# A change to a kernel

A Trainium2 kernel in Tile. Each change is traced through the code before it is run; then its result is given, and at the end why.

## The inputs

From the reference program:

~~~python
D_MODEL = 1024
BATCH = 1
SEQ = 1024
DEPTH = 2
N_A_LAYERS = DEPTH // 2
N_B_LAYERS = DEPTH - N_A_LAYERS
HG_HEADS = 8
HG_DIM = D_MODEL // HG_HEADS
HG_CHUNK = 32
SW_Q_HEADS = 16
SW_KV_HEADS = 4
SW_HEAD_DIM = D_MODEL // SW_Q_HEADS
SW_GROUP = SW_Q_HEADS // SW_KV_HEADS
SW_WINDOW = 128
REL_BUCKETS = 32
REL_MAX_DIST = 128
FFN_DIM = 2816
CONV_WIDTH = 3
ALPHA = (2.0 * DEPTH) ** 0.25
BETA = (8.0 * DEPTH) ** -0.25
LN_EPS = 1e-5
RMS_EPS = 1e-6
kernel_name = "yoco_hgrn2_swa_sink_convffn"
_drawn_inputs = setup_inputs
def setup_inputs(seed: int = 0) -> dict:
    key = jax.random.key(seed)
    ks = jax.random.split(key, 24)
    D, F = D_MODEL, FFN_DIM
    kv_dim = SW_KV_HEADS * SW_HEAD_DIM
    nrm = jax.random.normal
    x = nrm(ks[0], (BATCH, SEQ, D), jnp.float32)
    hgrn_w_in = nrm(ks[1], (N_A_LAYERS, D, 4 * D), jnp.float32) * D ** -0.5
    hgrn_w_in = hgrn_w_in.at[..., 2 * D:3 * D].multiply(BETA)
    hgrn_lb_logits = nrm(ks[2], (N_A_LAYERS + 1, D), jnp.float32) * 0.5
    hgrn_gnorm_w = 1.0 + 0.02 * nrm(ks[3], (N_A_LAYERS, HG_DIM), jnp.float32)
    hgrn_w_out = nrm(ks[4], (N_A_LAYERS, D, D), jnp.float32) * D ** -0.5 * BETA
    swa_w_q = nrm(ks[5], (N_B_LAYERS, D, D), jnp.float32) * D ** -0.5
    swa_sinks = nrm(ks[6], (N_B_LAYERS, SW_Q_HEADS), jnp.float32) * 0.5
    swa_w_out = nrm(ks[7], (N_B_LAYERS, D, D), jnp.float32) * D ** -0.5 * BETA
    shared_w_kv = nrm(ks[8], (D, 2 * kv_dim), jnp.float32) * D ** -0.5
    shared_w_kv = shared_w_kv.at[:, kv_dim:].multiply(BETA)
    rel_bias = nrm(ks[9], (REL_BUCKETS, SW_Q_HEADS), jnp.float32) * 0.5
    ffn_w_in = nrm(ks[10], (DEPTH, D, 2 * F), jnp.float32) * D ** -0.5 * BETA
    ffn_conv_w = nrm(ks[11], (DEPTH, CONV_WIDTH, 2 * F), jnp.float32) * CONV_WIDTH ** -0.5
    ffn_conv_b = nrm(ks[12], (DEPTH, 2 * F), jnp.float32) * 0.02
    ffn_w_out = nrm(ks[13], (DEPTH, F, D), jnp.float32) * F ** -0.5 * BETA
    ln_mix_g = 1.0 + 0.02 * nrm(ks[14], (DEPTH, D), jnp.float32)
    ln_mix_b = 0.02 * nrm(ks[15], (DEPTH, D), jnp.float32)
    ln_ffn_g = 1.0 + 0.02 * nrm(ks[16], (DEPTH, D), jnp.float32)
    ln_ffn_b = 0.02 * nrm(ks[17], (DEPTH, D), jnp.float32)
    return {"x": x, "hgrn_w_in": hgrn_w_in, "hgrn_lb_logits": hgrn_lb_logits,
            "hgrn_gnorm_w": hgrn_gnorm_w, "hgrn_w_out": hgrn_w_out,
            "swa_w_q": swa_w_q, "swa_sinks": swa_sinks, "swa_w_out": swa_w_out,
            "shared_w_kv": shared_w_kv, "rel_bias": rel_bias,
            "ffn_w_in": ffn_w_in, "ffn_conv_w": ffn_conv_w, "ffn_conv_b": ffn_conv_b,
            "ffn_w_out": ffn_w_out, "ln_mix_g": ln_mix_g, "ln_mix_b": ln_mix_b,
            "ln_ffn_g": ln_ffn_g, "ln_ffn_b": ln_ffn_b}
def setup_inputs(seed=0):
    import zlib
    import numpy as np
    out = dict(_drawn_inputs(seed))
    spreads = {}
    factors = {'hgrn_lb_logits': 4.483,
     'hgrn_gnorm_w': 25.717,
     'swa_sinks': 37.944,
     'rel_bias': 4.733,
     'ffn_conv_b': 8.0}
    for name, (base, spread) in spreads.items():
        noise = np.random.default_rng([zlib.crc32(name.encode()), seed]).standard_normal(out[name].shape)
        drawn = base * np.exp(spread * noise) if base else spread * noise
        out[name] = __import__('jax').numpy.asarray(drawn.astype(out[name].dtype))
    for name, factor in factors.items():
        out[name] = (out[name] * factor).astype(out[name].dtype)
    return out
~~~

## The kernel

This version passes the check below. Parts that the changes do not touch are left out, as marked.

~~~python
from contextlib import ExitStack, nullcontext
import numpy as np
import concourse.bass as bass
import concourse.tile as tile
from concourse import mybir
from concourse._compat import with_exitstack
from concourse.masks import make_identity
F32 = mybir.dt.float32
F32R = mybir.dt.float32r
U8 = mybir.dt.uint8
AF = mybir.ActivationFunctionType
ALU = mybir.AluOpType
P = 128
S = 1024
D = 1024
NB = S // P
KC = D // P
BL = 32
NH = 8
FF = 2816
NF = FF // P
ALPHA = float(4.0 ** 0.25)
# ... lines 23 to 43 left out
class Order:
    def __init__(self):
        self.t = 0.0
        self.chains = []
    def spawn(self, gen, delay=0.0):
        task = [self.t + delay, gen]
        self.chains.append(task)
        return task
    def step(self, task):
        try:
            wait = next(task[1])
            task[0] = self.t + wait
        except StopIteration:
            task[1] = None
            self.chains.remove(task)
    def tick(self):
        for task in sorted(self.chains, key=lambda k: k[0]):
# ... lines 61 to 63 left out
        for task in tasks:
# ... lines 65 to 67 left out
def trunk(ctx: ExitStack, tc: tile.TileContext, a: dict, out: bass.AP):
    nc = tc.nc
    PS = bass.MemoryType.PSUM
    od = Order()
    EN = mybir.EngineType
    cp = ctx.enter_context(tc.tile_pool(name="cp", bufs=1))
    sm = ctx.enter_context(tc.tile_pool(name="sm", bufs=2))
# ... lines 75 to 77 left out
    drp = ctx.enter_context(tc.tile_pool(name="drp", bufs=1, space=bass.MemoryType.DRAM))
    cp.tile([P, 224], F32, name="pad0")
    T = cp.tile([P, 2, KC, S], F32R, name="T")
    HL = cp.tile([P, 12 * 1024], F32R, name="HL")
    ident = cp.tile([P, P], F32, name="ident")
    nhalf = cp.tile([P, 1], F32, name="nhalf")
    par = cp.tile([P, 81], F32, name="par")
# ... lines 85 to 91 stand in the diff
    rbd = drp.tile([16, 2 * P], F32, name="rbd")
    lmd = drp.tile([2, 2, D], F32, name="lmd")
    bsd = [drp.tile([P, FF // 256, 2, D], F32, name=f"bsd{l}") for l in range(2)]
    def psmm():
        return mmp.tile([P, 512], F32, name="psmm")
    def psax():
        return axp.tile([P, 1024], F32, name="psax")
    def urgent():
        return tc.high_priority(offset=300)
# ... lines 101 to 110 left out
        for view, src in loads(raw):
# ... lines 112 to 119 left out
    def split_into(hl, raw, eng=None):
# ... lines 121 to 128 left out
    def col_unit(w, c0, eng=None):
        wv = w.rearrange("(kc p) c -> p kc c", p=P)
        hl = unit(lambda r: [(r.rearrange("p (k c) -> p k c", k=KC), wv[:, :, c0:c0 + P])], eng)
        return hl.rearrange("p h (k c) -> p h k c", k=KC)
    def mm3(ps, st, mv, start, stop, n=512, group=True):
        free = dict(skip_group_check=not group)
        nc.tensor.matmul(ps, st(0), mv(0), start=start, stop=False, **free)
# ... lines 136 to 141 stand in the diff
    def tr(ps, src):
        nc.tensor.transpose(ps, src, ident)
        od.t += 0.109
    def proj_T(hl, half, ps):
# ... lines 146 to 155 left out
    def split(hi, lo, src, eng=None):
        nc.scalar.copy(hi, src)
        return low_part(lo, src, hi, eng)
    def split_scaled(hi, lo, src, scale):
        nc.scalar.activation(hi, src, AF.Copy, scale=scale)
        nc.vector.scalar_tensor_tensor(lo, src, scale, hi.bitcast(F32), op0=ALU.mult, op1=ALU.subtract)
    half_stats = {}
    def ln_half(tb, i):
        if tb not in half_stats:
            half_stats[tb] = sm.tile([P, 2, 6], F32, name="st", bufs=8)
        nc.vector.bn_stats(half_stats[tb][:, i, :], Y[:, tb, i * 512:(i + 1) * 512])
    def ln_stats(tb):
        st = half_stats.pop(tb)
        mv = sm.tile([P, 2], F32, name="mv")
# ... lines 170 to 176 left out
        ps = psax()
        for kc in range(KC):
            tr(ps[:, kc * P:(kc + 1) * P], Y[:, tb, kc * P:(kc + 1) * P])
        ts = slice(tb * P, (tb + 1) * P)
        split(T[:, 0, :, ts], T[:, 1, :, ts], ps.rearrange("p (k t) -> p k t", k=KC))
    def ln_by_rows(tb, rows, dst, n=1):
        y = Y[:, tb, :]
        mv, rs = ln_stats(tb)
        parts = [slice(h * D // n, (h + 1) * D // n) for h in range(n)]
        for hs in parts:
            nc.vector.scalar_tensor_tensor(y[:, hs], y[:, hs], mv[:, 0:1], rows[0][:, hs],
                                           op0=ALU.subtract, op1=ALU.mult)
        for hs in parts:
# ... lines 190 to 197 left out
        ts = slice(t0 * P, t1 * P)
# ... lines 199 to 202 left out
    def out_unit(rows, u, eng=None):
        hl = unit(out_loads(rows, 0, (2 * u, 2 * u + 1)), eng)
# ... lines 205 to 208 left out
        first = ring["raw"]
# ... lines 210 to 216 left out
    def out_part(ps, us, tb, kcs, first=0, last=KC - 1):
        for kc in kcs:
            mm3(ps, lambda j: T[:, j, kc, tb * P:(tb + 1) * P], lambda j: us[kc][:, j, :], kc == first, kc == last)
            od.tick()
    def out_proj(us, begun, raws, rows, resid, ff, ln):
        tasks, late = [], []
        for tb in range(NB):
            nc.sync.dma_start(Y[:, tb, :], resid(tb))
        ff.row_loads()
        for tb, ps in enumerate(begun):
# ... lines 227 to 252 left out
    sub, add = ALU.subtract, ALU.add
    tt = nc.vector.tensor_tensor
# ... lines 255 to 257 left out
    class Up:
        def __init__(self, l, pool, rx):
            self.l, self.rx = l, rx
            self.wv = a["ffn_w_in"][l].rearrange("(kc p) c -> p kc c", p=P)
            first = pool.tile([P, 2, 2, 4, 512], F32R, name="TX")
            self.pair = first
            self.TX = [first[:, 0], first[:, 1], pool.tile([P, 2, 4, 512], F32R, name="TZ")]
            self.W, self.raw, self.pieces, self.turned = {}, {}, 0, set()
            self.lows, self.ahead, self.sums = [], None, list(range(FF // 128))
# ... lines 267 to 338 left out
        def weight_steps(self, fc):
            blocks, r1, r2 = self.raw.pop(fc)
            b11, b21, b12, b22 = r1[:, 0], r1[:, 1], r2[:, 0], r2[:, 1]
# ... lines 342 to 345 left out
            tt(b12, b22, b12, op=sub)
            tt(b22, b22, b11, op=sub)
            tt(b21, b21, b22, op=sub)
            yield
# ... lines 350 to 374 stand in the diff
                      3: lambda j, k: TX[1][:, j, k, :], 4: lambda j, k: T[:, j, 4 + k, 512:],
                      5: lambda j, k: T[:, j, k, 512:], 6: lambda j, k: TX[0][:, j, k, :],
# ... lines 377 to 385 left out
        def chained(self, p, fc, banks):
            A, B, M = [banks.get(i) for i in (1, 2, 5)]
            C = Y[:, 2 * (fc % 2):2 * (fc % 2) + 2, :]
            C11, C21, C12, C22 = C[:, 0, :512], C[:, 0, 512:], C[:, 1, :512], C[:, 1, 512:]
            self.product(p, fc, {2: B, 5: M, 3: M}.get(p, A), first=p in (1, 2, 5), group=p == 2)
            ahead, lows = self.ahead, self.lows
            if p == 3:
                tt(C12, C12, M, op=add)
                self.second = self.convolve(3, fc, C)
                if fc + 2 < NF:
                    self.ahead = ahead = self.weight_steps(fc + 2)
# ... lines 397 to 425 stand in the diff
            elif p == 1:
                nc.scalar.copy(C11, A)
                next(self.silu)
                next(self.silu, None)
        def begun(self, p, fc, ps, banks):
            C = Y[:, 2 * (fc % 2):2 * (fc % 2) + 2, :]
            C11, C21, C12, C22 = C[:, 0, :512], C[:, 0, 512:], C[:, 1, :512], C[:, 1, 512:]
# ... lines 433 to 443 left out
        def collect(self, p, fc, ps):
            C = Y[:, 2 * (fc % 2):2 * (fc % 2) + 2, :]
# ... lines 446 to 461 left out
        def convolve(self, p, fc, C):
# ... lines 463 to 468 left out
            for sh in (1, 2):
                nc.vector.scalar_tensor_tensor(c[:, sh:], u[:, :S - sh], cwt[:, l, 2 - sh, ci:ci + 1],
                                               c[:, sh:], op0=ALU.mult, op1=ALU.add)
            yield
            if part == 0:
# ... lines 474 to 480 stand in the diff
            ax = [tiles[i % 2][:, i // 2 * 512:(i // 2 + 1) * 512] for i in range(4)]
            for (p, fc), ps in zip([(p, fc) for p in (4, 5) for fc in range(2)], ax):
# ... lines 483 to 506 left out
            for p, fc in todo:
# ... lines 508 to 516 left out
                elif fc == 2 or fc == 3 and p == 1:
                    own = held[fc].get({6: 1, 7: 1, 4: 1, 3: 5}.get(p, p))
                    self.product(p, fc, own, first=p in (1, 2, 5), group=p == 2)
                    self.begun(p, fc, own, held[fc])
                    if p == 3:
# ... lines 522 to 528 stand in the diff
                if fc == NF - 1 and p in (5, 2, 4):
                    down.ahead.append(down.operands(0, len(down.ahead)))
            for _ in self.second:
                pass
    class Down:
        H = NF // 2
        ORDER = [1, 2, 5, 6, 7, 3, 4]
        def __init__(self, l, raw):
# ... lines 537 to 543 stand in the diff
            self.raw = self.raw[:3 - n] + [pool.tile([P, 1024], F32, name="rd")] + self.raw[3 - n:]
        def block_a(self, dst, k, ar, ac):
            nc.sync.dma_start(dst, gd[:, ac * self.H + k, ar * 512:(ar + 1) * 512])
# ... lines 547 to 552 left out
        def operands(self, i, k):
# ... lines 554 to 592 left out
            else:
                hl = T[:, (j - 7) // 4, (j - 7) % 4 * 2:(j - 7) % 4 * 2 + 2, :]
            hl = hl.rearrange("p h (b n) -> p h b n", b=2)
            split(hl[:, 0], hl[:, 1], x)
            return hl
# ... lines 598 to 610 stand in the diff
                task = ln(tb if p == 3 else tb + 4, self)
# ... lines 612 to 651 stand in the diff
    x = a["x"][0]
# ... lines 653 to 658 stand in the diff
                                    w_iv[:, 4 * u:4 * u + 4, 2 * D + h * P:2 * D + (h + 2) * P])])
        def one_load(h, g):
# ... lines 661 to 667 stand in the diff
            ps = psmm()
            proj_tok(us, tp, ps)
            return nc.scalar.copy(VT[0][:, :, 2 * tp:2 * tp + 2].rearrange("p e t c -> p t e c"),
# ... lines 671 to 673 left out
        one = hp.tile([P, P], F32, name="one")
        nc.gpsimd.memset(one, 1.0)
        A = hp.tile([P, NB, P], F32, name="A")
        nc.gpsimd.memset(A, 0.0)
        Ab = hp.tile([P, NB, BL], F32, name="Ab")
        nc.gpsimd.memset(Ab, 0.0)
# ... lines 680 to 686 stand in the diff
            def x_load(tb):
                nc.sync.dma_start(X[:, tb, :], x[tb * P:(tb + 1) * P, :])
            def x_block(tb):
                ps = psax()
                for kc in range(KC):
                    tr(ps[:, kc * P:(kc + 1) * P], X[:, tb, kc * P:(kc + 1) * P])
# ... lines 693 to 699 stand in the diff
            def x_pair(tb):
# ... lines 701 to 705 left out
            mf = hp.tile([P, 7 * BL + P], F32, name="fg")
            with tc.manual_schedule(engines={EN.PE, EN.SP, EN.Activation, EN.DVE}):
# ... lines 708 to 726 left out
                us = [hl.rearrange("p h (k c) -> p h k c", k=4)]
                x_block(0)
# ... lines 729 to 734 stand in the diff
                for tb in range(4, 6):
                    x_load(tb)
                rawf = one_load(0, 1)
                for tb in range(6, NB):
# ... lines 739 to 767 left out
        def conv_params():
            yield 290.0
            crs = []
            for l in range(2):
                for k in range(2):
                    cr = hp.tile([88, P], F32, name="cr", bufs=4)
                    for j in range(2):
                        q = 2 * k + j
                        src = a["ffn_conv_w"][l, q] if q < 3 else a["ffn_conv_b"][l]
                        nc.sync.dma_start(cr[44 * j:44 * (j + 1), :], src.rearrange("(c p) -> c p", p=P))
                    crs.append((l, k, cr))
            rb = hp.tile([32, 16], F32, name="rb")
            nc.sync.dma_start(rb, a["rel_bias"])
# ... lines 781 to 795 stand in the diff
        pools = {3: ExitStack(), 6: ExitStack()}
        SX = {}
        for p in (3, 6):
            SX[p] = pools[p].enter_context(tc.tile_pool(name=f"sx{p}", bufs=1, side="right", reuse_waits="tile")).tile(
                [P, 2, 4, 512], F32R, name=f"sx{p}")
        SX[7] = HL[:, :4096].rearrange("p (h k n) -> p h k n", h=2, k=4)
        blocks = lambda t: t.rearrange("p (k t) -> p k t", k=KC)
        for tb in range(4):
# ... lines 804 to 811 stand in the diff
            split(SX[3][:, 0, :, ts], SX[3][:, 1, :, ts], a12)
            split(SX[7][:, 0, :, ts], SX[7][:, 1, :, ts], a21)
        ring8 = HL[:, 4096:].rearrange("p (s h n) -> p s h n", s=8, h=2)
        pairs = [("fq", 1), ("g", 1), ("fq", 2), ("v", 2), ("fq", 3), ("g", 3), ("fq", 4), ("v", 4), ("fq", 5),
# ... lines 816 to 894 left out
        bank = {}
# ... lines 896 to 899 left out
        dest = {}
        H0, H1 = slice(0, 512), slice(512, 1024)
        def product(n, p):
            kind, h = pairs[n]
            if p == 1:
                bank[n] = {1: psmm()}
                if kind == "fq":
# ... lines 907 to 913 stand in the diff
                    dest[n] = [VT[h // 2][:, i].rearrange("p a b -> p (a b)") for i in range(2)]
            if p in (2, 5):
                bank[n][p] = psmm()
# ... lines 917 to 927 left out
            M = bank[n].get(5)
# ... lines 929 to 947 left out
                        state["kp"] = hp.tile([P, S], F32, name="kp")
# ... lines 949 to 958 left out
            if p == (3 if n < N - 1 else 4):
                if kind == "fq":
                    weights["out"][h] = D1, D0, state["kp"]
                    state["projected"] = h
                    if state["done"] == h - 1:
                        od.step(chain)
                elif kind == "v":
# ... lines 966 to 980 stand in the diff
                rv = r.rearrange("p (c b t) -> p c b t", b=P // BL, t=n)
# ... lines 982 to 999 left out
            def put(ps, m):
                pv = ps.rearrange("p (c t) -> p c t", c=NB)
                for b in range(P // (2 * m)):
# ... lines 1003 to 1008 stand in the diff
                q, k, Tm, off = level
                nq, nk = into or (q, k)
                view = lambda t, u: t.rearrange("p (b u m) -> p b u m", u=2, m=m)[:, :, u, :]
                tv = Tm[:, off:off + 2 * nb].rearrange("p (b u) -> p b u", u=2)
# ... lines 1013 to 1019 stand in the diff
                        nc.scalar.copy(view(nk, 1), view(k, 1))
                noff = 0 if i == 0 else off + 2 * nb
                last = nc.vector.tensor_tensor(tot[:, noff:noff + nb], tv[:, :, 0], tv[:, :, 1], op=ALU.mult)
# ... lines 1023 to 1041 stand in the diff
            column_sums(sums0, r0, 32)
            column_sums(sums1, r1, 16)
            column_sums(sums2, r2.rearrange("p j b u -> p (j b u)"), 16)
# ... lines 1045 to 1049 left out
            for j in range(2):
                dst = Ab.rearrange("p c (b u) -> p c b u", u=4)[:, :, :, 2:]
                place(dst, 2 + j, sums2[:, j * P:(j + 1) * P].rearrange("p (c b u) -> p c b u", c=NB, u=2), fours)
# ... lines 1053 to 1059 stand in the diff
            update(4)
            update(5, (qp, kp))
            place(Ab, 5, part(ps[:, :256]))
            place(Ab, 6, part(ps[:, 512:768]))
# ... lines 1064 to 1103 stand in the diff
                if c:
                    mm32(ps[:, cs], qp[:, cs], St[:, c, :], start=False)
            og = hp.tile([P, NB, P], F32, name="og")
            ss = sm.tile([P, NB], F32, name="ss")
            pv = ps.rearrange("p (c t) -> p c t", c=NB)
            for c in range(NB):
                nc.scalar.activation(og[:, c, :], pv[:, c, :], AF.Square, accum_out=ss[:, c:c + 1])
            nc.gpsimd.tensor_scalar(ss, ss, 1.0 / P, RMS_EPS, op0=ALU.mult, op1=ALU.add)
# ... lines 1112 to 1119 stand in the diff
                                                                   op0=ALU.mult, op1=ALU.mult)
            if h < NH - 1:
                gated(GT[h], slice(0, S))
# ... lines 1123 to 1125 left out
            else:
                for t in range(0, NB, 2):
                    ts = slice(t * P, (t + 2) * P)
# ... lines 1129 to 1132 left out
        rows1 = lambda k: [(0, P, wo[k * P:(k + 1) * P, :])]
        out_us = []
# ... lines 1135 to 1145 stand in the diff
            ts = (H0, H1)[half]
            ps = psmm()
            proj_T(w0[kind], half, ps)
            if kind == "f":
                forget(first[0], ts, ps, 0)
# ... lines 1151 to 1157 stand in the diff
            load_second(0)
            begin("f", 1)
# ... lines 1160 to 1163 left out
            for tb in range(4, NB):
                ts = slice(tb * P, (tb + 1) * P)
# ... lines 1166 to 1180 left out
            for n, p in seq[:-3]:
# ... lines 1182 to 1188 left out
                elif (n, p) == (N - 1, 6):
                    pools[6].close()
                    again = tc.tile_pool(name="ra", bufs=1, side="right", reuse_waits="tile")
                    RA = pools[6].enter_context(again).tile([P, 4, S], F32, name="RA")
                    for j in range(2):
                        nc.sync.dma_start(RA[:, 2 * j:2 * j + 2, :], hod[:, 2 * j:2 * j + 2, :])
                elif (n, p) == (N - 1, 7):
# ... lines 1196 to 1216 stand in the diff
                    b = place[N, (1, 1, 1, 1, (2, 0)[half])[min(k, 4)]]
                    mm3(ps, lambda j: ring8[:, b, j, k % 4 * P:k % 4 * P + P],
                        lambda j: T[:, j, k, half * 512:(half + 1) * 512], k == 0, k == KC - 1)
# ... lines 1220 to 1239 stand in the diff
            begun.append(ps[:, (tb - 4) * 512:(tb - 3) * 512])
            out_part(begun[tb], us, tb, range(KC - 1))
        od.finish([chain])
        pools[6].close()
        pools[3].close()
    Y = ctx.enter_context(tc.tile_pool(name="yp", bufs=1, side="right", reuse_waits="tile")).tile(
        [P, 8, D], F32, name="Y")
    def ffn(l, begun, us, late, rows, resid, end_rows, ln):
        with tc.tile_pool(name=f"t{l}", bufs=1, reuse_waits="tile") as pool:
            tail["R"] = pool.tile([P, 3, 1024], F32R, name="HT")
            raws, parts = late
            down = Down(l, raws)
            with tc.tile_pool(name=f"u{l}", bufs=1, reuse_waits="tile") as pu:
                up = Up(l, pu, raws)
# ... lines 1254 to 1260 stand in the diff
        return ln_mid(tb)
    lns = ffn(0, begun, us, late, rows1, lambda tb: x[tb * P:(tb + 1) * P, :],
              (a["ln_ffn_g"][0], a["ln_ffn_b"][0]), ln_next)
    with tc.tile_pool(name="at", bufs=1, reuse_waits="tile") as at:
# ... lines 1265 to 1269 left out
        at.tile([P, 112], F32, name="pad")
# ... lines 1271 to 1404 left out
        begun = []
# ... lines 1406 to 1524 left out
        ln_by_rows(tb, [down.free_rows(j) for j in range(2)], out[0, tb * P:(tb + 1) * P, :], 2 if tb == NB - 1 else 1)
# ... lines 1526 to 1545 left out
~~~

## The check

Each version is built for the chip and then run in the instruction-level simulator with its race detector on. The run must end, and the outputs must be finite and agree with the reference within bounds. A version can fail by a data race, a semaphore race, a deadlock, NaN or inf, wrong values, a read of memory that it has not written, or a refusal by the build. The simulator fills memory that was never written with NaN and refuses most reads of bytes that still belong to an earlier tile. Tile gives a tile its slot at its first write; tiles of one tag take their slots in the order in which the code first writes them, while other ready work may be reordered; a deadlock over slots is found when the kernel is built.

## Change 1, to the kernel above

~~~diff
--- before.py
+++ after.py
@@ -85,7 +85,8 @@
     cwt = cp.tile([P, 2, 4, 2 * NF], F32, name="cwt")
     lbt = cp.tile([P, 2, NH], F32, name="lbt")
     msk = cp.tile([P, 7 * BL + P], U8, name="msk")
-    cp.tile([P, 120], F32, name="pad1")
+    cp.tile([P, 119], F32, name="pad1")
+    relay = cp.tile([P, 1], F32, name="relay")[:1]
     h2d = drp.tile([P, 8, D], F32, name="h2d")
     ynd = drp.tile([P, 8, D], F32, name="ynd")
     gd = drp.tile([P, NF, S], F32, name="gd")
@@ -136,6 +137,44 @@
         nc.tensor.matmul(ps, st(0), mv(1), start=False, stop=False, **free)
         nc.tensor.matmul(ps, st(1), mv(0), start=False, stop=stop, **free)
         od.t += 3 * n / 2365.0
+    class Rows:
+        LAG = 16
+        def __init__(self):
+            self.queue, self.count = [], 0
+            self.owner = {}
+        def half(self, g, ps, key, st, mv, i, j, start, stop):
+            r = slice(64 * g, 64 * g + 64)
+            made = nc.tensor.matmul(ps, st(i)[r], mv(j)[r], start=start, stop=stop, skip_group_check=True)
+            was = self.owner.get(key)
+            if was is not None and was[0] != g:
+                self.after(made, self.after(nc.gpsimd.memset(relay, 0.0), was[1]))
+            self.owner[key] = g, made
+        def after(self, ins, before):
+            tc.add_manual_dep(ins.ins, before.ins.name,
+                              mybir.DependencyInfo(mybir.DependencyClass.Sync, mybir.DependencyReason.DATA),
+                              reason="rows")
+            return ins
+        def upper(self, now):
+            while self.queue and (now is None or self.queue[0][0] <= now):
+                _, args, after = self.queue.pop(0)
+                if args:
+                    self.half(1, *args)
+                if after:
+                    after()
+                if args:
+                    break
+        def mm3(self, ps, key, st, mv, start, stop):
+            for n, (i, j) in enumerate(((0, 0), (0, 1), (1, 0))):
+                self.half(0, ps, key, st, mv, i, j, start and n == 0, False)
+                self.queue.append((self.count + self.LAG, (ps, key, st, mv, i, j, False, stop and n == 2), None))
+                self.upper(self.count)
+                self.count += 1
+            od.t += 3 * 512 / 2390.0
+        def then(self, f):
+            self.queue.append((self.queue[-1][0], None, f))
+        def flush(self):
+            while self.queue:
+                self.upper(None)
     def mm32(ps, lhsT, rhs, start=True, stop=True, cost=0.218, **kw):
         nc.tensor.matmul(ps, lhsT, rhs, start=start, stop=stop, **kw)
         od.t += cost
@@ -350,25 +389,22 @@
             split(blocks(1, 0), blocks(1, 1), r1, self.lows)
             yield
             split(blocks(2, 0), blocks(2, 1), r2, self.lows if fc else None)
-        def down_load(self):
-            if not self.sums:
-                return
-            i, q = divmod(self.sums[0], 2)
-            self.own = Y[:, 6, :].rearrange("p (k b n) -> p k b n", k=2, b=2)
-            for k in range(2):
-                row = (k * (FF // 256) + i) * P
-                nc.sync.dma_start(self.own[:, k], self.quarter(a["ffn_w_out"][self.l][row:row + P, :], q))
         def quarter(self, rows, q):
             return rows.rearrange("p (b q n) -> p b q n", b=2, q=2)[:, :, q, :]
-        def down_sums(self):
+        def down_sums(self, at):
             if not self.sums:
                 return
             i, q = divmod(self.sums.pop(0), 2)
-            (b11, b12), (b21, b22) = [(self.own[:, k, 0], self.own[:, k, 1]) for k in range(2)]
+            own = Y[:, 6, :].rearrange("p (k b n) -> p k b n", k=2, b=2)
+            with tc.issue_after(at.ins):
+                for k in range(2):
+                    row = (k * (FF // 256) + i) * P
+                    nc.gpsimd.dma_start(own[:, k], self.quarter(a["ffn_w_out"][self.l][row:row + P, :], q))
+            (b11, b12), (b21, b22) = [(own[:, k, 0], own[:, k, 1]) for k in range(2)]
             for x, y, z in ((b11, b12, b11), (b12, b22, b12), (b22, b22, b11), (b21, b21, b22)):
-                tt(x, y, z, op=sub)
+                nc.gpsimd.tensor_tensor(x, y, z, op=sub)
             for k in range(2):
-                nc.sync.dma_start(self.quarter(bsd[self.l][:, i, k, :], q), self.own[:, k])
+                nc.gpsimd.dma_start(self.quarter(bsd[self.l][:, i, k, :], q), own[:, k])
         def product(self, p, fc, ps, first=True, group=True):
             TX = self.TX
             moving = {1: lambda j, k: T[:, j, k, :512], 2: lambda j, k: T[:, j, 4 + k, :512],
@@ -397,29 +433,27 @@
                     next(ahead)
                 if fc + 3 < NF:
                     self.weight_load(fc + 3)
-                self.down_load()
             elif p == 6:
                 nc.scalar.copy(C12, A)
                 next(self.second)
                 next(ahead, None)
                 next(self.second)
             elif p == 7:
-                nc.scalar.copy(C22, A)
+                done = nc.scalar.copy(C22, A)
                 tt(C22, C22, M, op=add)
                 next(ahead, None)
                 while lows:
                     lows.pop(0)()
                 if fc in (6, 9, 12, 15):
-                    self.down_sums()
-                    self.down_load()
+                    self.down_sums(done)
             elif p == 2:
                 tt(C11, C11, B, op=add)
                 next(self.second, None)
             elif p == 4:
-                nc.scalar.copy(C21, A)
+                done = nc.scalar.copy(C21, A)
                 self.silu = self.convolve(4, fc, C)
                 next(self.silu)
-                self.down_sums()
+                self.down_sums(done)
                 if fc == NF - 1:
                     next(self.silu)
                     next(self.silu, None)
@@ -474,7 +508,7 @@
                 nc.scalar.activation(c, c, AF.Silu)
             else:
                 tt(ca, ca, c, op=ALU.mult)
-                nc.sync.dma_start(gd[:, fc, :], ca)
+                self.stored = nc.sync.dma_start(gd[:, fc, :], ca)
         def run(self, ready, down):
             od.finish(ready[:4])
             tiles = [psax(), psax()]
@@ -522,7 +556,6 @@
                         self.second = iter([0, 0])
                         self.ahead = self.weight_steps(4)
                         next(self.ahead)
-                        self.down_load()
                 else:
                     with tc.manual_schedule(engines={EN.PE, EN.Activation, EN.DVE}):
                         self.chained(p, fc, held[fc])
@@ -537,7 +570,8 @@
             self.last = l == 1
             self.w, self.sums, self.tasks, self.ahead = a["ffn_w_out"][l], bsd[l], [], []
             self.raw = list(raw)
-        def begin(self, pool, banks):
+        def begin(self, pool, banks, after):
+            self.after = after
             self.banks = banks
             self.R = pool.tile([P, 2, self.H, 512], F32, name="R")
             n = len(self.ahead) % 3
@@ -598,13 +632,14 @@
         def evacuate(self, p, tb, ps, ln):
             lo, hi = [Y[:, t, :].rearrange("p (h n) -> p h n", h=2) for t in (tb, tb + 4)]
             both = ps.unsqueeze(1).to_broadcast([P, 2, 512])
-            if p == 1:
-                for y in (lo, hi):
-                    nc.vector.scalar_tensor_tensor(y, y, ALPHA, both, op0=ALU.mult, op1=ALU.add)
-            elif p in (6, 7):
-                tt(hi, hi, both, op=add)
-            for y in {2: [lo[:, 0]], 5: [lo[:, 1], hi[:, 1]], 6: [lo[:, 1]], 3: [lo[:, 1]], 4: [hi[:, 0]]}.get(p, []):
-                tt(y, y, ps, op=add)
+            with urgent():
+                if p == 1:
+                    for y in (lo, hi):
+                        nc.vector.scalar_tensor_tensor(y, y, ALPHA, both, op0=ALU.mult, op1=ALU.add)
+                elif p in (6, 7):
+                    tt(hi, hi, both, op=add)
+                for y in {2: [lo[:, 0]], 5: [lo[:, 1], hi[:, 1]], 6: [lo[:, 1]], 3: [lo[:, 1]], 4: [hi[:, 0]]}.get(p, []):
+                    tt(y, y, ps, op=add)
             if p in (2, 3, 4, 7):
                 ln_half(tb if p in (2, 3) else tb + 4, 0 if p in (2, 4) else 1)
             if p in (3, 4):
@@ -612,40 +647,46 @@
                 if task is not None:
                     self.tasks.append(od.spawn(task))
         def product(self, i, ln):
-            p, H = self.ORDER[i], self.H
+            p, H, rows = self.ORDER[i], self.H, self.rows
             banks = self.banks[i % 2]
-            hls, late = dict(enumerate(self.ahead)) if i == 0 else {}, H - (4 if p == 4 or self.last and p == 3 else 5)
-            if self.last and p == 4:
-                late = 0
+            hls = dict(enumerate(self.ahead)) if i == 0 else {}
+            groups = [range(4), range(4, 8), range(8, H)]
             held = []
-            steps = [(k, tb) for k in range(late) for tb in range(4)]
-            for k, tb in steps + [(k, tb) for tb in range(4) for k in range(late, H)]:
+            def done(tb):
+                if i < 2:
+                    self.later.append(lambda: self.evacuate(p, tb, banks[tb], ln))
+                elif i == 3 or self.last and p == 3:
+                    held.append(tb)
+                    if tb > 1:
+                        self.evacuate(p, held.pop(0), banks[tb - 2], ln)
+                    if tb == 3:
+                        for t in held:
+                            self.evacuate(p, t, banks[t], ln)
+                else:
+                    self.evacuate(p, tb, banks[tb], ln)
+            for k, tb in [(k, tb) for ks in groups for tb in range(4) for k in ks]:
                 if k not in hls:
                     hls[k] = self.operands(i, k)
                 hl = hls[k]
-                mm3(banks[tb], lambda j: hl[:, j, 0, tb * P:(tb + 1) * P], lambda j: hl[:, j, 1, :],
-                    k == 0, k == H - 1)
+                rows.mm3(banks[tb], (i % 2, tb), lambda j, hl=hl, tb=tb: hl[:, j, 0, tb * P:(tb + 1) * P],
+                         lambda j, hl=hl: hl[:, j, 1, :], k == 0, k == H - 1)
                 od.tick()
                 if k == H - 1:
-                    if i < 2:
-                        self.later.append(lambda p=p, tb=tb: self.evacuate(p, tb, banks[tb], ln))
-                    elif i == 3 or self.last and p == 3:
-                        held.append(tb)
-                        if tb > 1:
-                            self.evacuate(p, held.pop(0), banks[tb - 2], ln)
-                    else:
-                        self.evacuate(p, tb, banks[tb], ln)
+                    rows.then(lambda tb=tb: done(tb))
                 yield
-            for tb in held:
-                self.evacuate(p, tb, banks[tb], ln)
         def run(self, end_rows, ln):
-            self.later = [lambda tb=tb: nc.sync.dma_start(Y[:, tb, :], ynd[:, tb, :]) for tb in (0, 4, 1, 5, 2, 6, 3, 7)]
+            def row_load(tb):
+                with tc.issue_after(self.after.ins):
+                    nc.sync.dma_start(Y[:, tb, :], ynd[:, tb, :])
+            self.later = [lambda tb=tb: row_load(tb) for tb in (0, 4, 1, 5, 2, 6, 3, 7)]
+            self.rows = Rows()
             for i in range(7):
                 for n, _ in enumerate(self.product(i, ln)):
                     if n % 4 == 3 and 44 * i + n > 8 and self.later:
                         self.later.pop(0)()
                     if i == 5 and n == 20:
                         row_tiles([self.free_rows(j) for j in range(2)], *end_rows)
+            self.rows.flush()
             return self.tasks
         def free_rows(self, j):
             return self.R[:, 0, 2 * j:2 * j + 2, :].rearrange("p a n -> p (a n)")
@@ -653,6 +694,7 @@
     w_in = a["hgrn_w_in"][0]
     w_iv = w_in.rearrange("(kc p) c -> p kc c", p=P)
     hod = drp.tile([P, 6, S], F32, name="hod")
+    ctx.enter_context(tc.tile_pool(name="rpad", bufs=1, side="right")).tile([P, 8], F32, name="rpad")
     with tc.tile_pool(name="hp", bufs=1, reuse_waits="tile") as hp:
         def v_load(h, u):
             return load(lambda r: [(r.rearrange("p (k c) -> p k c", k=4),
@@ -661,7 +703,7 @@
             c0 = g * D + h * P
             return load(lambda r: [(r.rearrange("p (k c) -> p k c", k=KC), w_iv[:, :, c0:c0 + P])])
         VT, GT = {}, {}
-        state = {"first": -1, "turned": -1, "summed": -1, "done": -1, "values": 1, "projected": -1}
+        state = {"first": -1, "turned": -1, "summed": -1, "wide": -1, "done": -1, "values": 1, "projected": -1}
         def v_block(us, tp):
             if tp == 0:
                 VT[0] = hp.tile([P, 2, NB, P], F32, name="V")
@@ -680,7 +722,7 @@
         xpool = ExitStack()
         X = xpool.enter_context(tc.tile_pool(name="xp", bufs=1, side="right", reuse_waits="tile")).tile(
             [P, NB, D], F32, name="X")
-        XF = {tb: hp.tile([P, S], F32, name=n) for tb, n in enumerate(("kp", "og", "G0", "G1", "qp", "tot", "St", "kd"))}
+        XF = {tb: hp.tile([P, S], F32, name=n) for tb, n in enumerate(("kp", "og", "gt1", "gt2", "qp", "tot", "St", "kd"))}
         with tc.tile_pool(name="ep", bufs=1, reuse_waits="tile") as ep:
             pr = ep.tile([81, P], F32, name="pr")
             turned_x = {}
@@ -693,7 +735,18 @@
                 ts, part = slice(tb * P, (tb + 1) * P), ps.rearrange("p (k t) -> p k t", k=KC)
                 cast = nc.scalar.copy(T[:, 0, :, ts], part)
                 turned_x[tb] = cast, low_part(T[:, 1, :, ts], part, T[:, 0, :, ts], None)
-                nc.scalar.copy(XF[tb], ps)
+                if tb < 4:
+                    copies[tb] = ps
+                    if tb:
+                        x_copy(tb)
+                else:
+                    a21, s1 = XF[tb][:, :512], XF[tb][:, 512:]
+                    nc.scalar.copy(a21, ps[:, :512])
+                    tt(s1, a21, ps[:, 512:], op=add)
+                    tt(a21, XF[tb - 4][:, :512], a21, op=sub)
+            copies = {}
+            def x_copy(tb):
+                nc.vector.tensor_copy(XF[tb], copies[tb])
             def x_single(tb):
                 yield 0.0
                 x_block(tb)
@@ -729,6 +782,7 @@
                 for _ in range(16):
                     tr(ps[:, :P], ident)
                 us.append(split_into(hl_at(3), raw1).rearrange("p h (k c) -> p h k c", k=4))
+                x_copy(0)
                 ahead = [od.spawn(x_single(1), 1.2), od.spawn(x_pair(2), 3.0)]
                 v_block(us, 0)
                 od.finish(ahead)
@@ -781,15 +835,13 @@
             oh = hp.tile([32, 2 * P], F32, name="oh")
             nc.sync.dma_start(oh, a["onehot"])
             yield 12.0
-            for l, k, cr in crs:
-                ps = psax()
-                nc.tensor.transpose(ps[:, :88], cr, ident[:88, :88])
-                nc.vector.tensor_copy(cwt[:, l, 2 * k:2 * k + 2, :], ps[:, :88].rearrange("p (a b) -> p a b", a=2))
-                yield 1.0
             ps = psax()
-            nc.tensor.matmul(ps[:16, :2 * P], rb, oh, start=True, stop=True)
+            for i, (l, k, cr) in enumerate(crs):
+                nc.tensor.transpose(ps[:, 88 * i:88 * i + 88], cr, ident[:88, :88])
+            nc.tensor.matmul(ps[:16, 512:512 + 2 * P], rb, oh, start=True, stop=True)
+            nc.vector.tensor_copy(cwt.rearrange("p a b c -> p (a b c)"), ps[:, :4 * 88])
             rl = hp.tile([16, 2 * P], F32, name="oh")
-            nc.vector.tensor_copy(rl, ps[:16, :2 * P])
+            nc.vector.tensor_copy(rl, ps[:16, 512:512 + 2 * P])
             yield 1.0
             nc.sync.dma_start(rbd, rl)
         params = od.spawn(conv_params())
@@ -804,8 +856,6 @@
             ts = slice(tb * P, (tb + 1) * P)
             hf, sf = blocks(XF[tb]), blocks(XF[tb + 4])
             a11, a12, a21, s1 = hf[:, :4], hf[:, 4:], sf[:, :4], sf[:, 4:]
-            tt(s1, a21, s1, op=add)
-            tt(a21, a11, a21, op=sub)
             tt(a11, s1, a11, op=sub)
             tt(a12, a12, a11, op=sub)
             split(SX[6][:, 0, :, ts], SX[6][:, 1, :, ts], a11)
@@ -907,7 +957,7 @@
                     assert state["first"] >= h - 1
                     dest[n] = hp.tile([P, S], F32, name="fg"), hp.tile([P, S], F32, name="qs")
                 elif kind == "g":
-                    dest[n] = [hp.tile([P, S], F32, name=f"G{(h + i) % 2}") for i in range(2)]
+                    dest[n] = [hp.tile([P, S], F32, name=f"gt{(h + i) % 3}") for i in range(2)]
                     GT[h], GT[h + 1] = dest[n]
                 else:
                     VT[h // 2] = hp.tile([P, 2, NB, P], F32, name="V")
@@ -966,15 +1016,19 @@
                     od.spawn(turn_values(h))
         def turn_values(h):
             for e in range(2):
-                yield (0.5, 3.0)[e]
+                yield (0.5, 1.5)[e]
                 v = VT[h // 2][:, e]
                 ps = psax()
                 for c in range(NB):
                     tr(ps[:, c * P:(c + 1) * P], v[:, c, :])
-                nc.scalar.copy(v, ps.rearrange("p (c t) -> p c t", c=NB))
+                with urgent():
+                    nc.scalar.copy(v, ps.rearrange("p (c t) -> p c t", c=NB))
+                yield 1.5
                 state["values"] = h + e
         weights = {"out": {}}
         def recur(h, qs, fg, kp):
+            SP = {0: (7.5, 4.4, 4.4, 2.8, 2.8, 3.2, 8.0), NH - 1: (7.0, 4.2, 4.2, 2.4, 2.6, 2.6, 8.0)}.get(
+                h, (7.0, 5.0, 5.0, 2.8, 2.8, 3.2, 8.0))
             qp = hp.tile([P, S], F32, name="qp")
             tot = hp.tile([P, S], F32, name="tot")
             def column_sums(ps, r, n):
@@ -1003,6 +1057,13 @@
                     o = 2 * m * b
                     nc.scalar.copy(A[o:o + m, :, o + m:o + 2 * m], pv[o:o + m, :, o + m:o + 2 * m])
             level = [qp, kp, fg, 0]
+            kept = []
+            def again():
+                if h < NH - 1:
+                    return psax()
+                if not kept:
+                    kept.append(psax())
+                return kept[0]
             def update(i, into=None):
                 m = 1 << i
                 nb = S // (2 * m)
@@ -1013,7 +1074,7 @@
                 with urgent() if i else nullcontext():
                     newest[0] = nc.vector.tensor_tensor(view(nq, 1), view(q, 1),
                                                         tv[:, :, 0:1].to_broadcast([P, nb, m]), op=ALU.mult)
-                    (nc.gpsimd if i else nc.vector).tensor_tensor(view(nk, 0), view(k, 0),
+                    (nc.gpsimd if 0 < i and h < NH - 1 else nc.vector).tensor_tensor(view(nk, 0), view(k, 0),
                                                                   tv[:, :, 1:2].to_broadcast([P, nb, m]), op=ALU.mult)
                     if into:
                         nc.scalar.copy(view(nq, 0), view(q, 0))
@@ -1023,19 +1084,20 @@
                 level[:] = nq, nk, tot, noff
                 return last
             yield 0.0
-            r0 = hp.tile([P, S], F32, name="St")
-            nc.vector.tensor_tensor(r0, qs, kp, op=ALU.mult)
-            nc.vector.tensor_tensor(qp, qs, fg, op=ALU.mult)
-            r1 = hp.tile([P, S // 2], F32, name="kd")
-            nc.vector.tensor_tensor(r1, kp[:, 0::2], qp[:, 1::2], op=ALU.mult)
-            update(0)
-            r2 = hp.tile([P, 2, S // 4, 2], F32, name="og")
-            for j in range(2):
-                nc.vector.tensor_tensor(r2[:, j], kp[:, j::4].unsqueeze(2).to_broadcast([P, S // 4, 2]),
-                                        qp.rearrange("p (b u) -> p b u", u=4)[:, :, 2:], op=ALU.mult)
-            update(1)
+            with urgent() if h == 0 else nullcontext():
+                r0 = hp.tile([P, S], F32, name="St")
+                nc.vector.tensor_tensor(r0, qs, kp, op=ALU.mult)
+                nc.vector.tensor_tensor(qp, qs, fg, op=ALU.mult)
+                r1 = hp.tile([P, S // 2], F32, name="kd")
+                nc.vector.tensor_tensor(r1, kp[:, 0::2], qp[:, 1::2], op=ALU.mult)
+                update(0)
+                r2 = hp.tile([P, 2, S // 4, 2], F32, name="og" if h < NH - 1 else "gt2")
+                for j in range(2):
+                    nc.vector.tensor_tensor(r2[:, j], kp[:, j::4].unsqueeze(2).to_broadcast([P, S // 4, 2]),
+                                            qp.rearrange("p (b u) -> p b u", u=4)[:, :, 2:], op=ALU.mult)
+                update(1)
             state["first"] = h
-            yield {0: 7.5, NH - 1: 8.0}.get(h, 5.0)
+            yield SP[0]
             ps = psax()
             sums0, sums1, sums2 = ps[:, :256], ps[:, 256:384], ps[:, 512:768]
             part = lambda t: t.rearrange("p (c t) -> p c t", c=NB)
@@ -1053,7 +1115,7 @@
             place(Ab, 4, part(ps[:, 768:]))
             q2, k2 = hp.tile([P, S], F32, name="St"), hp.tile([P, S], F32, name="kd")
             update(3, (q2, k2))
-            yield 4.2
+            yield SP[1]
             ps = psax()
             scores(part(ps[:, :256]), qp, kp)
             scores(part(ps[:, 512:768]), q2, k2)
@@ -1064,40 +1126,40 @@
             for b in range(P // BL):
                 bs = slice(b * BL, (b + 1) * BL)
                 nc.scalar.copy(A[bs, :, bs], Ab[bs])
-            yield 4.2
+            yield SP[2]
             pss = psax(), psax()
             wide_scores(pss[0], 32, q2, k2)
             wide_scores(pss[1], 64, qp, kp)
             update(6)
             for ps, m in zip(pss, (32, 64)):
                 put(ps, m)
-            yield 2.2
+            state["wide"] = h
+            yield SP[3]
             off = level[3]
-            ps = psax()
+            ps = again()
             for c in range(NB):
                 cs = slice(c * P, (c + 1) * P)
                 tr(ps[:, cs], kp[:, cs])
             kd = hp.tile([P, S], F32, name="kd")
-            nc.scalar.copy(kd, ps)
+            with urgent():
+                nc.scalar.copy(kd, ps)
             state["turned"] = h
-            yield 2.2
+            yield SP[4]
             while state["values"] < h:
                 yield 0.3
             V = VT[h // 2][:, h % 2]
-            ps = psax()
+            ps = again()
             for c in range(NB - 1):
                 cs = slice(c * P, (c + 1) * P)
                 mm32(ps[:, cs], kd[:, cs], V[:, c, :])
             St = hp.tile([P, NB, P], F32, name="St")
-            for c in range(NB - 1):
-                pc = ps[:, c * P:(c + 1) * P]
-                if c == 0:
-                    nc.vector.tensor_copy(St[:, 1, :], pc)
-                else:
-                    nc.vector.scalar_tensor_tensor(St[:, c + 1, :], St[:, c, :], tot[:, off + c:off + c + 1], pc,
-                                                   op0=ALU.mult, op1=ALU.add)
-            yield 2.6
-            ps = psax()
+            with urgent():
+                nc.vector.tensor_copy(St[:, 1, :], ps[:, :P])
+                for c in range(1, NB - 1):
+                    nc.vector.scalar_tensor_tensor(St[:, c + 1, :], St[:, c, :], tot[:, off + c:off + c + 1],
+                                                   ps[:, c * P:(c + 1) * P], op0=ALU.mult, op1=ALU.add)
+            yield SP[5]
+            ps = again()
             for c in range(NB):
                 cs = slice(c * P, (c + 1) * P)
                 mm32(ps[:, cs], A[:, c, :], V[:, c, :], stop=c == 0)
@@ -1112,8 +1174,8 @@
             nc.gpsimd.tensor_tensor(ss, ss, nhalf.to_broadcast([P, NB]), op=ALU.pow)
             nc.vector.tensor_tensor(og, pv, ss.unsqueeze(2).to_broadcast([P, NB, P]), op=ALU.mult)
             state["summed"] = h
-            yield 8.0
-            ps = psax()
+            yield SP[6]
+            ps = again()
             for c in range(NB):
                 tr(ps[:, c * P:(c + 1) * P], og[:, c, :])
             gated = lambda dst, ts: nc.vector.scalar_tensor_tensor(dst, ps[:, ts], par[:, 80:81], GT[h][:, ts],
@@ -1135,11 +1197,21 @@
         def out_split(raw, u):
             hl = split_into(hl_at(u), raw)
             out_us.extend([hl[:, :, :512], hl[:, :, 512:]])
+        tasks = {}
         def every_head():
             for h in range(NH):
                 while state["projected"] < h:
                     yield 0.3
-                yield from recur(h, *weights["out"].pop(h))
+                task = tasks.pop(h, None) or recur(h, *weights["out"].pop(h))
+                for wait in task:
+                    while h == NH - 2 and state["summed"] == h and wait > 0 and not tasks:
+                        if state["projected"] > h:
+                            tasks[h + 1] = recur(h + 1, *weights["out"].pop(h + 1))
+                            next(tasks[h + 1]), next(tasks[h + 1])
+                        else:
+                            yield 0.6
+                            wait -= 0.6
+                    yield wait
                 state["done"] = h
         chain = od.spawn(every_head())
         def begin(kind, half):
@@ -1151,7 +1223,7 @@
             else:
                 nc.scalar.activation(first["fqg".index(kind)][:, ts], ps, AF.Silu)
         with tc.manual_schedule(engines={EN.PE, EN.SP}):
-            first = [hp.tile([P, S], F32, name=n) for n in ("fg", "qs", "Gx")]
+            first = [hp.tile([P, S], F32, name=n) for n in ("fg", "qs", "gt0")]
             state["kp"] = hp.tile([P, S], F32, name="kp")
             GT[0] = first[2]
             load_first(0)
@@ -1196,21 +1268,13 @@
                     out_split(oraw[0], 0)
                 elif (n, p) == (N - 1, 3):
                     oraw += [load(out_loads(rows1, 0, (2 * u, 2 * u + 1))) for u in (1, 2)]
-            while state["done"] < NH - 2:
-                od.step(chain)
-            while state["first"] < NH - 1:
-                od.step(chain)
-            again = [hp.tile([P, S], F32, name=n) for n in ("fg", "qs")]
-            for j in range(2):
-                nc.sync.dma_start(again[j], hod[:, 4 + j, :])
-            heads = [RA[:, j] for j in range(4)] + again + [GT[NH - 2]]
-            def moves(half):
+            def back(half, hs):
                 ts = slice(512 * half, 512 * half + 512)
-                for h in (0, 2):
-                    split(T[:, 0, h:h + 2, ts], T[:, 1, h:h + 2, ts], RA[:, h:h + 2, ts])
-                for h in range(4, NH - 1):
-                    split(T[:, 0, h, ts], T[:, 1, h, ts], heads[h][:, ts])
-            GT[NH - 1] = hp.tile([P, S], F32, name="G1")
+                for h in hs:
+                    n = 2 if h < 4 else 1
+                    src = RA[:, h:h + n, ts] if h < 4 else heads[h - 4][:, ts].unsqueeze(1)
+                    split(T[:, 0, h:h + n, ts], T[:, 1, h:h + n, ts], src)
+            GT[NH - 1] = hp.tile([P, S], F32, name="gt1")
             for half in range(2):
                 ps = psmm()
                 for k in range(KC):
@@ -1220,20 +1284,27 @@
                     od.tick()
                 nc.scalar.activation(GT[NH - 1][:, (H0, H1)[half]], ps, AF.Silu)
                 if half == 0:
-                    moves(0)
+                    back(0, (0, 2))
                     for u in (1, 2):
                         out_split(oraw[u], u)
+            while state["first"] < NH - 1:
+                od.step(chain)
+            heads = [hp.tile([P, S], F32, name=n) for n in ("fg", "qs")]
+            for j in range(2):
+                nc.sync.dma_start(heads[j], hod[:, 4 + j, :])
+            heads.append(GT[NH - 2])
+            back(0, range(4, NH - 1))
         od.finish([params])
         out_split(load(out_loads(rows1, 0, (6, 7))), 3)
         late = late_begin(rows1)
         us = out_us
-        begun = []
-        for tb in range(4):
-            begun.append(psmm())
-            out_part(begun[tb], us, tb, range(KC - 1))
+        begun = [psmm() for _ in range(4)]
+        for hs in (range(4), range(4, KC - 1)):
+            for tb in range(4):
+                out_part(begun[tb], us, tb, hs)
         with tc.issue_after(newest[0].ins):
-            moves(1)
-        while state["summed"] < NH - 1:
+            back(1, (0, 2, *range(4, NH - 1)))
+        while state["wide"] < NH - 1:
             od.step(chain)
         ps = psax()
         for tb in range(4, 6):
@@ -1254,7 +1325,7 @@
                 lns = out_proj(us, begun, parts, rows, resid, up, up.ln)
                 up.run(lns, down)
             with tc.tile_pool(name=f"d{l}", bufs=1, reuse_waits="tile") as pd:
-                down.begin(pd, up.pairs)
+                down.begin(pd, up.pairs, up.stored)
                 return down.run(end_rows, ln)
     def ln_next(tb, down):
         ln_by_rows(tb, [down.free_rows(j) for j in range(2)], h2d[:, tb, :])
~~~

### Trace

1. The hunks, in order.
- `pad1` goes from 120 to 119 floats; `relay`, one float, joins `cp`.
- `Rows` splits each down product into matmuls on partitions 0:64 and 64:128, with Pool memsets of `relay` between them.
- `down_sums` moves to Pool (DMA in, subtractions, DMA out) on `Y[:, 6, :]`; `down_load` goes.
- `gd`'s DMA is kept as `self.stored`; `begin` takes it.
- `evacuate` gets priority; `product`/`run` of Down are reordered into k groups 0-3, 4-7, 8-10.
- `rpad`, 8 floats, on the right side.
- `G0/G1/Gx` become `gt0/gt1/gt2`; the first two subtractions move into `x_block`.
- `conv_params` uses one `psax`.
- `recur`: new waits, `again()`, tag `gt2` for head 7's `r2`, DVE instead of Pool for head 7.
- `every_head` may start head 7 inside head 6's last wait.
- `moves` becomes `back`; the `done` guard goes; `out_part` is regrouped; `summed` becomes `wide`.

2. Can two row tiles meet in one bank? The Trainium skill's PSUM page says two TensorE writes from different row tiles into one bank collide, and queue order does not help. A tb holds 4·3 = 12 lower matmuls in groups one and two, 9 in group three. The upper half issues item c-16 at count c. c=16: lower in tb 1, upper item 0 in tb 0. c=48: lower back in tb 0, upper item 32 in tb 2. c=105: lower tb 1, upper item 89 in tb 3. c=132: lower in the other bank set, upper item 116 in tb 2. The lower and the upper matmul issued at one count are never in the same bank. Every change of half runs `self.after(made, self.after(nc.gpsimd.memset(relay, 0.0), was[1]))`: the memset waits for the earlier matmul, and the matmul waits for the memset, both `Sync`. The wait is on the producer itself, so it is a completion wait.

3. Can that chain cycle? `made` is traced before its memset. The memset needs `was[1]`, an older matmul, and the older memset of `relay`, which needs a matmul that is also older than `made`. All edges go back in matmul order. The direction of `add_manual_dep` is dependent first, matching `after`. No cycle.

4. Accumulation flags: `start and n == 0` goes only to the lower half; the upper always has start False and is ordered after that lower matmul. The start clears the bank's bits and sets the written ones, so the upper half adds. The stop sits on upper n == 2, k = 10. Sums are complete: three splits times two halves.

5. Does a late upper matmul read an overwritten operand? An operand's last lower use in group one is step 15 and its upper use comes 16 matmuls later, about step 21. The printed part of the slots, `T[:, (j - 7) // 4, ...]`, gives eight T slots behind seven others: 15 if used as a ring. Operand 0 is then replaced by operand 15, product 1 k=4, at step 44+16=60; operand 10's last use is near step 49, its replacement near 91. The slot formula is left out, but the printed index leaves room. The lambdas bind `hl=hl, tb=tb`.

6. Evacuations. Product 0: pops at n=11,15,...,39 take the eight row loads; tb 0 is done near step 40, popped at 43. The other three go at n=3,7,11 of product 1, before product 2 reuses bank set 0. Product 1's go by n=11 of product 2. Product 3's held ones all trace about 6 steps into product 4, before product 5. `then` uses `self.queue[-1]`, never empty right after `mm3`; `flush` runs the last function entry too. `done` has its own tb, and p, banks belong to each generator. `row_tiles` at i=5, n=20 overwrites R slots 0-3: operands 0-7 are built by n=19, more than before.

7. `down_sums`: SBUF operands only, legal on Pool; no cast in the DMAs. `at` is a ScalarE copy and the DMAs are on Pool, so `issue_after` adds no edge, which costs ordering preference only: Tile still tracks `Y[:, 6]` and `bsd`. Calls: p=4 for fc 3..21 gives 19, plus four, 23 against 22 sums; the 22nd falls at fc 20, before `down.operands(0, ...)` at fc 21. `stored` is set before `begin`.

8. `x_block`: for tb≥4, s1 = a21 + PSUM half, then a21 = a11 - a21, with a11 from `XF[tb - 4]`. `x_copy(0)` precedes the spawned singles; 1-3 copy at once. The deleted lines computed the same two values in the same order. One PSUM input per instruction. tb 0's `psax` lives longer; one other PSUM tile is visible in between.

9. `conv_params`: columns 88·i, i=2l+k, ending at 352, inside one bank; flat `cwt` index is l·176+(2k+j)·44+c, equal to 88(2l+k)+44j+c. The matmul at 512 is the other bank. Correct.

10. Tags: GT0=gt0, GT1=gt1, GT2=gt2, GT3=gt0, GT4=gt1, GT5=gt2, GT6=gt0, GT7=gt1. Each replaces a gate three heads older, looser than the old two. Head 7's `r2` in gt2 follows GT5, finished with head 5. GT6 in gt0 stays live.

11. Overlap: head 7's prefix writes qp, tot, St, kd, gt2 after `summed` is 6. Head 6 then reads only og and GT6. Safe. The two `next` calls reach the `SP[0]` yield; resuming continues correctly.

12. The removed `while state["done"] < NH - 2`. Could `back(0, range(4, NH - 1))` read GT6 before head 6 gates it? `first` becomes 7 inside head 6's last wait, so the loop on `first` does not by itself guarantee it; wrong values would follow. The clock decides. Head 6 can start at fq6's p=3; fq7 is projected at its p=4, 7+6=13 products later, 13·4·0.649 = 34 µs. GT7 adds 16·0.649 = 10.4, giving 44. Head 6's waits sum to 7+5+5+2.8+2.8+3.2+8 = 33.8, a few more for tick rounding and 0.6 polling. Its own matmuls advance both sides. Head spacing before that is 14 products, 36.4, so little lag builds up. Head 6 should be traced as done some µs before the read. This closes on the estimate, not on a guard.

13. `again()`: head 7 keeps one `psax`, main takes another after `wide`; the two of `pss` have been read by `put` by then. Reuse within the kept tile is tracked. `out_part` needs T heads 0-6 for half 0, from `back(0)`; kc=7 is left for later. The single-head `unsqueeze(1)` matches `T[:, 0, h:h + 1, ts]`. `heads` in fg/qs come after `first` is 7, when the prefix has read both.

14. Space: about 32 bytes on each side if rounded; the total cannot be formed.

15. Weighing: the riskiest new access is the two-row-tile accumulation, closed by the `relay` chain; next is GT6's read, closed by the clock estimate. No certain fault was found. The forecast is a pass, with doubt on the unguarded GT6 read and the exact space.

Verdict before the run: it passes the check (chance of passing: 74 in 100).

### Result

The version passed the check.

## Why change 1 passed

A near version failed with a data race:

~~~text
PsumBankConflict: PSUM bank conflict (core 0): PE WRITE(psmm_5336) and the earlier PE WRITE(psmm_5336) both use PSUM bank 0, partitions 0-31, and nothing orders them: the earlier instruction is PE instruction #5354 and engine PE is only synchronized with PE instructions through #5318. PSUM collision: two Tensor Engine matmuls from different row tiles (stationary operands at SBUF partitions 0 and 64, tiling mode 64x128) write the same PSUM bank quadrant (partitions 0-127 and 0-127) without ordering. The PE array runs different row tiles of one tiling mode concurrently; on trn2 this is NRT error 1004 (PSUM_COLLISION) at 4 or more fp32 columns per matmul and silently wrong sums at 1-2 columns.
[cut]
~~~

From that version to this one:

~~~diff
--- before.py
+++ after.py
@@ -86,5 +86,6 @@
     lbt = cp.tile([P, 2, NH], F32, name="lbt")
     msk = cp.tile([P, 7 * BL + P], U8, name="msk")
-    cp.tile([P, 120], F32, name="pad1")
+    cp.tile([P, 119], F32, name="pad1")
+    relay = cp.tile([P, 1], F32, name="relay")[:1]
     h2d = drp.tile([P, 8, D], F32, name="h2d")
     ynd = drp.tile([P, 8, D], F32, name="ynd")
@@ -140,14 +141,18 @@
         LAG = 16
         def __init__(self):
-            self.queue, self.count, self.last = [], 0, {}
+            self.queue, self.count = [], 0
+            self.owner = {}
         def half(self, g, ps, key, st, mv, i, j, start, stop):
             r = slice(64 * g, 64 * g + 64)
             made = nc.tensor.matmul(ps, st(i)[r], mv(j)[r], start=start, stop=stop, skip_group_check=True)
-            before = self.last.get(key)
-            if before is not None and before[0] != g:
-                tc.add_manual_dep(made.ins, before[1].ins.name,
-                                  mybir.DependencyInfo(mybir.DependencyClass.Sync, mybir.DependencyReason.DATA),
-                                  reason="rows")
-            self.last[key] = g, made
+            was = self.owner.get(key)
+            if was is not None and was[0] != g:
+                self.after(made, self.after(nc.gpsimd.memset(relay, 0.0), was[1]))
+            self.owner[key] = g, made
+        def after(self, ins, before):
+            tc.add_manual_dep(ins.ins, before.ins.name,
+                              mybir.DependencyInfo(mybir.DependencyClass.Sync, mybir.DependencyReason.DATA),
+                              reason="rows")
+            return ins
         def upper(self, now):
             while self.queue and (now is None or self.queue[0][0] <= now):
~~~

The easiest place to break is a PSUM bank in Down's products, where each bank receives matmuls from operand partitions 0:64 and then 64:128. The rule comes from both the skill's PSUM page and the message: two TensorE writes from different row tiles of one tiling mode into one bank quadrant must be ordered by synchronization, because queue order is not enough.

The near version called `tc.add_manual_dep(made.ins, before[1].ins.name, ...)` with class `Sync`, from one PE matmul to another. Its message shows that this did not give the wait: the earlier write is PE instruction #5354, while PE is "only synchronized with PE instructions through #5318". Likely the builder emits no wait for a PE-to-PE edge; the message shows only that the order is missing.

The passing version sends the order through another engine: `self.after(made, self.after(nc.gpsimd.memset(relay, 0.0), was[1]))`. The Pool memset waits for the old owner's matmul, and the new matmul waits for the memset, so both edges cross engines. `self.owner` is keyed by `(i % 2, tb)` and lives across all seven products, so a bank's reuse two products later is covered too. The memset writes only `relay`, which no printed line reads. The lower half alone starts a group, and the chain orders the upper half after it. A chip run: not run.

The trace in hindsight. The forecast was right. Step 2 decided it, with step 3 excluding a cycle; its counts hold (16, 48, 105 and 132 put lower and upper halves in different banks). It did not ask why a Pool memset was needed instead of a direct PE edge.

Step 1 misnames what moves into `x_block`: the two operations are one addition (`s1`) and one subtraction (`a21`), not "the first two subtractions"; step 8 has them right.

Step 10 is false in "Each replaces a gate three heads older": that holds for GT3 to GT7, while GT1 and GT2 take `gt1` and `gt2` after the x copies `XF[2]` and `XF[3]`.

Step 12 rested on a clock estimate and on the left-out `pairs` and `seq`; the passing version has that unguarded GT6 read, and the result settles it for this schedule. Step 5 rested on the left-out slot formula and step 14 on sizes; the pass settles both for this build.

To carry over. When matmuls are split into row tiles of one tiling mode that accumulate in one PSUM bank quadrant, check at every change of row tile that the new matmul really waits for the old one's completion. A manual `Sync` edge between two PE instructions did not provide that here, while a chain through a Pool instruction did.
